# A change to a kernel

A Trainium2 kernel in raw Bass. Each change is traced through the code before it is run; then its result is given, and at the end why.

## The inputs

From the reference program:

~~~python
D_MODEL = 1024
BATCH = 1
SEQ = 256
DEPTH = 2
HEAD_DIM = 64
ROPE_THETA = 10000.0
RET_HEADS = 4
RET_DK = 64
RET_DV = 64
RET_CHUNK = 128
SWA_Q_HEADS = 6
SWA_KV_HEADS = 2
SWA_WINDOW = 128
SWA_BLOCK = 128
MLA_HEADS = 6
MLA_Q_RANK = 384
MLA_KV_RANK = 256
MLA_NOPE = 64
MLA_ROPE = 32
MLA_V = 64
MLA_BLOCK = 128
RET_W = RET_HEADS * RET_DV
SWA_W = SWA_Q_HEADS * HEAD_DIM
MLA_W = MLA_HEADS * MLA_V
D_MIX = RET_W + SWA_W + MLA_W
IN_SIZES = (
    RET_HEADS * RET_DK,
    RET_HEADS * RET_DK,
    RET_W,
    RET_W,
    SWA_Q_HEADS * HEAD_DIM,
    SWA_KV_HEADS * HEAD_DIM,
    SWA_KV_HEADS * HEAD_DIM,
    MLA_Q_RANK,
    MLA_KV_RANK,
    MLA_ROPE,
)
IN_COLS = sum(IN_SIZES)
N_EXPERTS = 16
N_GROUPS = 4
EXPERTS_PER_GROUP = N_EXPERTS // N_GROUPS
TOP_K = 2
D_EXPERT = 256
DEEPNORM_ALPHA = (2 * DEPTH) ** 0.25
DEEPNORM_BETA = (8 * DEPTH) ** -0.25
LN_EPS = 1e-5
RMS_EPS = 1e-6
NEG_INF = -1e30
N_HEADS = 8
N_KV_HEADS = 2
GQA_GROUP = N_HEADS // N_KV_HEADS
def setup_inputs(seed=0):
    out = dict(first_inputs(seed))
    for name, value in second_inputs(seed + 1).items():
        if name != "x":
            out[name + "_2"] = value
    return out
def setup_inputs(seed=0):
    import zlib
    import numpy as np
    out = dict(_drawn_inputs(seed))
    spreads = {}
    factors = {'ret_gn_w': 8.0,
     'swa_sinks': 8.0,
     'mla_q_norm_w': 5.607,
     'mla_kv_norm_w': 5.541,
     'b_gate_2': 8.0,
     'attn_sink_2': 23.925}
    for name, (base, spread) in spreads.items():
        noise = np.random.default_rng([zlib.crc32(name.encode()), seed]).standard_normal(out[name].shape)
        drawn = base * np.exp(spread * noise) if base else spread * noise
        out[name] = __import__('jax').numpy.asarray(drawn.astype(out[name].dtype))
    for name, factor in factors.items():
        out[name] = (out[name] * factor).astype(out[name].dtype)
    return out
~~~

## The kernel

This version passes the check below. Parts that the changes do not touch are left out, as marked.

~~~python
import numpy as np
import concourse.bass as bass
from concourse import mybir
from contextlib import ExitStack
F32 = mybir.dt.float32
F32R = mybir.dt.float32r
I32 = mybir.dt.int32
ACT = mybir.ActivationFunctionType
ALU = mybir.AluOpType
AX = mybir.AxisListType
P = 128
T = 256
NC = T // P
D = 1024
DK = D // P
# ... lines 16 to 27 left out
NE, FE = 16, 256
# ... lines 29 to 34 left out
RING = 3
# ... lines 36 to 63 left out
def _constants():
    f = np.float32
    parts = []
    def put(name, a):
        a = np.ascontiguousarray(a, dtype=f).reshape(P, -1)
        CONST[name] = (sum(p.shape[1] for p in parts), a.shape[1])
        parts.append(a)
    def rotary(theta, d):
        inv = (f(theta) ** (-np.arange(0, d, 2, dtype=f) / f(d))).astype(f)
        ang = np.arange(T, dtype=f)[:, None] * inv[None]
        by_chunk = lambda t: t.reshape(NC, P, d // 2).transpose(1, 0, 2)
        return by_chunk(np.cos(ang)), by_chunk(np.sin(ang))
# ... lines 76 to 92 left out
    common = sum(p.shape[1] for p in parts)
# ... lines 94 to 99 left out
    for w in POOLS:
        lo, hi = np.clip(t - w // 2, 0, T), np.clip(t + w // 2, 0, T)
        s = np.arange(T)[:, None]
        mats.append(np.where((s >= lo) & (s < hi), 1.0 / (hi - lo), 0.0) - (s == t))
    second = np.stack(mats, 1).reshape(NC, P, len(POOLS), T).transpose(1, 0, 2, 3).reshape(P, -1)
    first = np.pad(first, ((0, 0), (0, second.shape[1] - first.shape[1])))
    return np.concatenate([np.concatenate(parts, 1), first, second], 1).astype(f), common, second.shape[1]
# ... lines 107 to 117 left out
def job_table(jobs):
    at, count, release = {}, {}, []
    for n, (name, signal) in enumerate(jobs):
        at.setdefault(name, n)
        count[signal] = count.get(signal, 0) + 1
        release.append((signal, count[signal]))
# ... lines 124 to 131 left out
    def __init__(self, sem, per_layer, first=0):
        self.sem, self.per_layer, self.first = sem, per_layer, first
    def after(self, l, n):
        return l * self.per_layer + (n + self.first)
def program(nc, a, out):
    ctx = ExitStack()
    with ctx:
        def sb(name, shape, dt=F32):
            return ctx.enter_context(nc.sbuf_tensor("sb_" + name, shape, dt))
        def signal(name, per_layer=0, first=0):
            return Signal(ctx.enter_context(nc.semaphore(name)), per_layer, first)
        with ExitStack() as dense:
            ring = lambda name, dt: [dense.enter_context(nc.sbuf_tensor(f"sb_{name}{i}", [P, SLAB], dt)) for i in range(RING)]
            raw, whi, wlo = ring("raw", F32), ring("whi", F32R), ring("wlo", F32R)
        slabs = [sb(f"moe{i}", [P, SLAB]) for i in range(3 * RING)]
        x = sb("x", [P, NC, D])
        op_hi = sb("op_hi", [P, DK, T], F32R)
        op_lo = sb("op_lo", [P, DK, T], F32R)
        lat_hi = sb("lat_hi", [P, 5, T], F32R)
# ... lines 151 to 157 stand in the diff
        rows_of = sb("rows_of", [COLS + 2 * DK * DEPTH, P])
        cols = sb("cols", [P, COLS])
        cur1 = sb("cur1", [P, 7])
        cur2 = sb("cur2", [P, 28])
        sinks = sb("sinks", [P, DEPTH, SWH])
        sinks2 = sb("sinks2", [P, DEPTH, AH])
        nsink = sb("nsink", [P, 2 * AH])
        rbias = sb("rbias", [P, 16])
        poolw = sb("poolw", [P, 4, P])
        half = sb("half", [P, 16])
        rw = sb("rw", [P, DK * NE + 16])
        small = sb("small", [P, 512])
        overflow = sb("overflow", [P, 1], I32)
        pick = sb("pick", [P, 3 * P], F32R)
# ... lines 172 to 176 left out
        unit_work = sb("unit_work", [P, 2 * NC * FE])
        xT = sb("xT", [P, DK, T])
        with ExitStack() as taken:
            xs_hi, xs_lo = (taken.enter_context(nc.sbuf_tensor("sb_" + name, [P, NC, DK, P], F32R)) for name in ("xs_hi", "xs_lo"))
        xT2, sums_of = sb("xT2", [P, DK, T]), sb("sums_of", [P, NC, D])
        in_slot = sb("in_slot", [P, NC, NE, CAP], F32R)
# ... lines 183 to 186 left out
        xg = sb("xg", [P, 2, DK, 8 * CAP])
# ... lines 188 to 230 left out
        normed = proj[:, :, GB:GB + D]
# ... lines 232 to 271 left out
        TPB = 4
        HB, AB = 4, 6
        def by_quarter(ch, h, k):
            return bank[(6, 7, 0, 1)[2 * h + k // 2]][:, (k % 2) * P:(k % 2) * P + P]
        def ybank(ch, n):
            return bank[2 * ch + n]
        def gather_bank(k):
            return bank[(5, 6, 7, 4, 5, 6, 7, 5)[k]]
        def late_bank(k):
# ... lines 281 to 287 stand in the diff
        rw_summed, rw_total, rw_centred = signal("rw_summed"), signal("rw_total"), signal("rw_centred")
        first_hi, first_lo = signal("first_hi"), signal("first_lo")
        part_hi, part_lo = signal("part_hi"), signal("part_lo")
        first_ss, first_rstd = signal("first_ss"), signal("first_rstd")
        moe_in = [signal(f"moe_in{i}", 16 * moe_uses(i)) for i in range(MOE_RING + MOE_FIRST)]
        F = {}
        for name, n, first in (
            ("x_ready", 4, 2), ("cols", 1, 0), ("cur", 1, 0), ("opT", 8, 0), ("op_hi", 4, 0), ("op_lo", 4, 0),
            ("blk_c0", 5, 0), ("proj", 10, 0), ("ss_raw", 4, 0), ("ssq", 1, 0), ("rstd", 1, 0), ("latT", 3, 0),
# ... lines 297 to 308 left out
        ):
            F[name] = signal("f_" + name, n, first)
# ... lines 311 to 320 left out
        ):
            G[name] = signal("g_" + name, n, first)
        final_ss, final_rstd = signal("final_ss"), signal("final_rstd")
        final_scaled, final_a, final_d = signal("final_scaled"), signal("final_a"), signal("final_d")
# ... lines 325 to 328 left out
        def split_hi(act, raw_count, number, slot, first=HALF, second=HALF, parts=(0, 1)):
            for i, (r, h) in enumerate(halves((raw[slot], whi[slot]), first, second)):
                if i not in parts:
                    continue
                if i == 0:
                    act.wait_ge(slab_done.sem, number + 1)
                act.wait_ge(raw_in[slot][i].sem, raw_count)
                nc.scalar.activation(h, r, ACT.Copy).then_inc(hi_made.sem, 1)
        def split_lo(dve, number, slot, first=HALF, second=HALF, parts=(0, 1), on=nc.vector):
            for i, (r, h, o) in enumerate(halves((raw[slot], whi[slot], wlo[slot]), first, second)):
                if i not in parts:
                    continue
                dve.wait_ge(hi_made.sem, number * 2 + (i + 1))
                on.tensor_tensor(o, r, h.bitcast(F32), ALU.subtract).then_inc(lo_made.sem, 1)
        def products(ps, hi, lo, wh, wl, first, last):
            nc.tensor.matmul(ps, hi, wh, start=first, stop=False)
            nc.tensor.matmul(ps, hi, wl, start=False, stop=False)
            return nc.tensor.matmul(ps, lo, wh, start=False, stop=last)
        def moe_done(engine, l, s, layers_ago=0):
            done = F["done_b" if s % 2 else "done_a"]
            engine.wait_ge(done.sem, done.after(l, s // 2 + 1 - layers_ago * (MOE // 2)))
# ... lines 350 to 360 left out
        def _(sp):
# ... lines 362 to 365 left out
            def load(number, slot, pieces, at_once=False):
                if at_once:
                    sp.wait_ge(lo_made.sem, number * 2 + 2)
                for i in (1, 0) if at_once else (0, 1):
                    if not at_once:
                        sp.wait_ge(lo_made.sem, number * 2 + (i + 1))
# ... lines 372 to 387 left out
            for l in range(DEPTH):
# ... lines 389 to 407 left out
                for i, name in enumerate(("ln1_g", "ln1_b")):
                    sp.wait_ge(F["x_ready"].sem, F["x_ready"].after(l, 0))
                    sp.dma_start(table[:, i, :], a[name][bass.ds(l, 1), :].to_broadcast([P, D])).then_inc(F["table"].sem, 16)
# ... lines 411 to 429 left out
                for i in range(RING):
                    number = slab_number(0, S1, l, S1 - RING + i)
                    expert_slab(MOE_FIRST + RAW_SLOT[i], lambda: sp.wait_ge(lo_made.sem, number * 2 + (2 + 2 * RING)))
                for s in range(MOE_FIRST):
                    number = slab_number(0, S1, l, S1_OUT)
                    expert_slab(s, lambda: sp.wait_ge(slab_done.sem, number + (1 + RING)))
                for i in range(RING):
                    number = slab_number(0, S1, l, S1 - RING + i)
                    expert_slab(MOE_FIRST + WHI_SLOT[i], lambda: sp.wait_ge(slab_done.sem, number + (1 + RING)))
                    expert_slab(MOE_FIRST + WLO_SLOT[i], lambda: None)
                expert_slab(MOE_FIRST + XT_SLOT, lambda: sp.wait_ge(F["logit"].sem, F["logit"].after(l, 8)))
                for i, name in enumerate(("ln2_g", "ln2_b")):
                    sp.wait_ge(F["ln1"].sem, F["ln1"].after(l, 4))
                    sp.dma_start(table[:, i, :], a[name][bass.ds(l, 1), :].to_broadcast([P, D])).then_inc(F["table"].sem, 16)
# ... lines 444 to 448 left out
            def ffn(l, j0, w1, w3, w2):
                def up(number, j, u):
                    for h in range(2):
# ... lines 452 to 454 left out
                        load(number + h, slot, up_pieces(l, w1, w3, h, u, slot))
                def down(number, j, u):
                    slot = j % RING
                    v = raw[slot][:, :].rearrange("p (k n) -> p k n", n=D)
                    s = w2[bass.ds(l, 1), bass.ds(u * FE, FE), :].rearrange("l (k p) n -> p (l k) n", p=P)
                    load(number, slot, [(v[:, i:i + 1, :], s[:, i:i + 1, :]) for i in range(2)])
                up(slab_number(BASE2, S2, l, j0), j0, 0)
                with sp.Fori(1, NU2) as u:
                    if j0 == 0:
                        moe_done(sp, DEPTH, last_use(RAW_SLOT[2]), 1)
                    j = u * 3 + (j0 - 1)
                    up(slab_number(BASE2, S2, l, j), j0 + 2, u)
                    down(slab_number(BASE2, S2, l, j + 2), j0 + 4, u - 1)
                j = j0 + 3 * NU2 - 1
                down(slab_number(BASE2, S2, l, j), j, NU2 - 1)
            for l in range(DEPTH):
# ... lines 471 to 477 left out
                sp.dma_start(table[:, :, :].rearrange("p b d -> p (b d)"), a["b_gate_2"][bass.ds(l, 1), :].to_broadcast([P, 2 * D])).then_inc(G["bgate"].sem, 16)
# ... lines 479 to 489 left out
                if l == DEPTH - 1:
                    sp.wait_ge(G["gate_in"].sem, G["gate_in"].after(l, 8))
                    sp.dma_start(table[:, 0, :], a["final_norm_2"].rearrange("(o n) -> o n", o=1).to_broadcast([P, D])).then_inc(block2_in.sem, 16)
                ffn(l, S2_FFN2, a["ffn2_w1_2"], a["ffn2_w3_2"], a["ffn2_w2_2"])
            for ch in range(NC):
                for nh, done in enumerate((final_a, final_d) if ch == 0 else (final_d, final_a)):
                    sp.wait_ge(done.sem, ch + 1)
                    cols_of = slice(512 * nh, 512 * nh + 512)
                    sp.dma_start(out[0, ch * P:ch * P + P, cols_of], normed[:, ch, cols_of]).then_inc(stored.sem, 16)
            sp.wait_ge(stored.sem, 64)
# ... lines 500 to 506 stand in the diff
            pool.sem_inc(F["done_b"].sem, MOE // 2)
            nc.gpsimd.memset(rw[:, DK * NE:], 0.0)
            small_loads = (
                (const[:, P:COMMON], a["constants"][:, P:COMMON]),
                (sinks[:].rearrange("p l h -> p (l h)"), a["swa_sinks"].rearrange("(o l) h -> o (l h)", o=1).to_broadcast([P, DEPTH * SWH])),
                (sinks2[:].rearrange("p l h -> p (l h)"), a["attn_sink_2"].rearrange("(o l) h -> o (l h)", o=1).to_broadcast([P, DEPTH * AH])),
                (rbias[:], a["router_bias"].rearrange("(o n) -> o n", o=1).to_broadcast([P, 16])),
                (rw[:, 0:DK * NE].rearrange("p (k n) -> p k n", k=DK), a["router_w"].rearrange("(k p) n -> p k n", p=P)),
            )
# ... lines 516 to 519 left out
            for name, n in VECTORS1 + VECTORS2 + NORM1:
                pool.dma_start(rows_of[r:r + DEPTH * n, :], a[name].rearrange("l (k p) -> (l k) p", p=P)).then_inc(cols_in.sem, 16)
                r += DEPTH * n
            for dst, src in small_loads:
                pool.dma_start(dst, src).then_inc(small_in.sem, 16)
            pool.wait_ge(small_in.sem, 16 * len(small_loads))
            pool.sem_inc(set_up.sem, 1)
            pool.wait_ge(lo_made.sem, 2 * S1_UQ + 2 * RING)
            pool.dma_start(per_block[:], a["constants"][:, COMMON:COMMON + PER_BLOCK]).then_inc(block_in.sem, 16)
            def rotate(x1, x2, cos, sin, t1, t2):
# ... lines 530 to 532 left out
                pool.drain()
                tt(x1, x1, cos, ALU.mult)
                tt(x2, x2, cos, ALU.mult)
                pool.drain()
                tt(x1, x1, t2, ALU.subtract)
                tt(x2, x2, t1, ALU.add)
                pool.drain()
            def heads(view, h, d, tab, n):
                return view.rearrange("p (h d) -> p h d", d=d)
            for l in range(DEPTH):
# ... lines 543 to 549 left out
                pool.drain()
# ... lines 551 to 563 left out
                pool.drain()
# ... lines 565 to 575 left out
                for n in range(4):
                    if n == 1:
                        for h in range(2):
                            pool.wait_ge(F["xs_hi"].sem, F["xs_hi"].after(l, h + 1))
                            lo, hi = (t[:, 0, 4 * h:4 * h + 4, :] for t in (xs_lo, xs_hi))
                            v = x[:, 0, 512 * h:512 * h + 512].rearrange("p (q j) -> p j q", j=4)
                            nc.gpsimd.tensor_tensor(lo, v, hi.bitcast(F32), ALU.subtract).then_inc(F["xs_lo0"].sem, 1)
                    if n == 2:
                        moe_done(pool, l, last_use(WLO_SLOT[1]))
                        pool.wait_ge(lo_made.sem, 2 * RING + 2 * slab_number(0, S1, l + 1, 1) + 1)
                        split_lo(pool, slab_number(0, S1, l + 1, 1), 1, parts=(1,), on=nc.gpsimd)
# ... lines 587 to 601 left out
            for l in range(DEPTH):
# ... lines 603 to 611 left out
                    rotate(qk[:, :, 0:8], qk[:, :, 8:16], *tabs, *tmp)
                    src = proj[:, ch, AK:AK + 128].rearrange("p (g d) -> p g d", g=AG)
                    for e in range(2):
                        nc.gpsimd.tensor_copy(ak2[:, ch, :, e, :], src)
                pool.drain()
                pool.sem_inc(G["rot"].sem, 1)
                rms(l, 2)
            for ch in range(NC):
                pool.wait_ge(final_ss.sem, ch + 1)
# ... lines 621 to 627 stand in the diff
            def slab_ready(number):
                pe.wait_ge(lo_made.sem, number * 2 + 2 * (1 + RING))
            def tile(slot, n, half, k, c0, width):
                o = (k * n if k < half else HALF + (k - half) * n) + c0
                return whi[slot][:, o:o + width], wlo[slot][:, o:o + width]
            def tile_pair(slot, k):
                return (t[slot][:, :].rearrange("p (i k n) -> p i k n", i=2, n=FE)[:, :, k, :] for t in (whi, wlo))
            def slab(number, slot, n, tiles, dst, opening, closing, c0_signal=None, hi=op_hi, lo=op_lo, before=None, paired=False, first_half=False):
                if not first_half:
                    slab_ready(number)
                for ch in range(NC):
                    for k, t in enumerate(tiles):
# ... lines 640 to 643 left out
                        if first_half and ch == 0 and k == 1:
                            pe.wait_ge(lo_made.sem, number * 2 + (1 + 2 * RING))
                        if first_half and ch == 0 and k == len(tiles) // 2:
                            slab_ready(number)
                        tok = slice(ch * P, ch * P + P)
                        w = tile_pair(slot, k) if paired else tile(slot, n, (len(tiles) + 1) // 2, k, 0, n)
                        i = products(dst(ch), hi[:, t, tok], lo[:, t, tok], *w,
                                     opening and k == 0, closing and k == len(tiles) - 1)
# ... lines 652 to 664 left out
            def slabs_by_chunk(number, slot, dst, c0_signal, before, paired, hi_ready=None):
                for ch in range(NC):
                    for s in range(2):
                        at = (slot + s) % RING
                        if ch == 0:
                            slab_ready(number + s)
# ... lines 671 to 687 left out
                            i.then_inc(slab_done.sem, 1)
                    if ch == 0:
                        i.then_inc(c0_signal.sem, 1)
            def unit_up(number, slot, h_signal, before, paired):
                slab(number, slot, 512, range(0, 4), lambda ch: bank[HB + ch][:, :], True, False, before=before, paired=paired)
                slab(number + 1, (slot + 1) % RING, 512, range(4, 8), lambda ch: bank[HB + ch][:, :], False, True, h_signal, before=before, paired=paired)
            def unit_transposes(S, l, before, n):
                pe.wait_ge(S["a"].sem, S["a"].after(l, 2 * n))
                for f in range(2):
# ... lines 697 to 703 stand in the diff
                    final = m == len(parts) - 1
                    if final and between is not None:
                        between()
# ... lines 707 to 721 stand in the diff
            by_chunk, by_half = ((0, 0), (0, 1), (1, 0), (1, 1)), ((0, 0), (1, 0), (0, 1), (1, 1))
            def units(S, l, base, per_layer, j0, count, n0, before, parts, between=None, paired=True):
                num = lambda j: slab_number(base, per_layer, l, j)
                if l == 0 and j0 == 0:
# ... lines 726 to 738 stand in the diff
                unit_transposes(S, l, 0, n0 + count)
                unit_down(S, l, num(j + 2), (j0 + 4) % RING, n0 + count - 1, by_chunk[2:4])
                unit_down(S, l, num(j + 3), (j0 + 5) % RING, n0 + count, parts, True, last_hi, last_lo, S["y_part"], between=between)
            class Jobs:
                def __init__(self, S, l, release):
                    self.S, self.l, self.release, self.n = S, l, release, 0
                def take(self):
                    n, self.n = self.n, self.n + 1
                    if n >= 4:
                        name, count = self.release[n - 4]
                        wait(self.S, name, self.l, count)
                    return bank[4 + n % 4]
                def done(self, i):
                    i.then_inc(self.S["job"].sem, 1)
            def transposed_tiles(jobs, tiles):
                for o in range(0, len(tiles), 2):
# ... lines 755 to 759 left out
                    jobs.done(i)
            far = []
            for l in range(DEPTH):
                jobs = Jobs(F, l, RELEASE1)
                num = lambda j: slab_number(0, S1, l, j)
# ... lines 765 to 779 left out
                def block1(b, j, before=None, halves=range(2), first_half=False):
                    n = BLOCKS1[b][1]
                    at = 2 * (b % 2)
                    for h in halves:
                        slab(num(j + h), (j + h) % RING, n, range(4 * h, 4 * h + 4), lambda ch: bank[at + ch][:, 0:n],
# ... lines 785 to 791 left out
                else:
                    slabs_by_chunk(num(0), 0, lambda ch: bank[ch][:, :], F["blk_c0"], x_ready((0, DK - 2), (0, DK - 1)), False,
                                   lambda: wait(F, "op_hi", l, 1))
                block1(1, 2)
                pe.wait_ge(cols_in.sem, 16 * (len(VECTORS1) + len(VECTORS2) + len(NORM1)))
# ... lines 797 to 807 left out
                for h in range(2):
                    slab(num(S1_UQ + h), (S1_UQ + h) % RING, 288, range(3), lambda ch: bank[2 + 4 * h + ch][:, 0:288], True, True, None, lat_hi, lat_lo)
                for h in range(2):
                    slab_ready(num(S1_UKV + h))
# ... lines 812 to 827 left out
                def softmax_scores(q, k, group, width):
                    for qc, kc in ((0, 0), (1, 0), (1, 1)):
# ... lines 830 to 832 left out
                        jobs.done(i)
                def probs_transposed(S, group, s, nseg, nh):
                    wait(S, "probs", l, group + 1)
                    for seg in range(nseg):
# ... lines 837 to 839 left out
                        jobs.done(i)
                def head_outputs(pairs, value, probs, tiles):
                    for o in range(0, len(tiles), 2):
# ... lines 843 to 849 left out
                        jobs.done(i)
# ... lines 851 to 857 left out
                for qc, kc in ((0, 0), (1, 0), (1, 1)):
                    both = jobs.take(), jobs.take()
                    for n in range(3):
                        for g, b in enumerate(both):
                            i = nc.tensor.matmul(b[:, n * P:n * P + P], swa_q(2 * n + g, qc), swa_k(2 * n + g, kc), start=True, stop=True)
                            if n == 2:
                                jobs.done(i)
# ... lines 865 to 882 left out
                for pair in range(RH // 2):
# ... lines 884 to 887 left out
                    for e, b in enumerate(both):
                        jobs.done(nc.tensor.matmul(b[:, T:T + P], k[e][:, P:T], q[e][:, P:T], start=True, stop=True))
# ... lines 890 to 900 left out
                jobs.done(i)
                for g in range(2):
# ... lines 903 to 906 left out
                    for seg in range(3):
# ... lines 908 to 910 left out
                        jobs.done(i)
# ... lines 912 to 917 left out
                slab_ready(num(S1_OUT))
                for tiles, ready in (((2, 3), 2), ((0, 1), 5)):
                    wait(F, "mix_lo", l, ready)
                    for ch in range(NC):
                        for t in tiles:
                            tok = slice(ch * P, ch * P + P)
                            i = products(ybank(ch, 0)[:, :], op_hi[:, t, tok], op_lo[:, t, tok], *tile(S1_OUT % RING, 512, 2, t, 0, 512), False, False)
                i.then_inc(slab_done.sem, 1)
                slab(num(S1_OUT + 1), (S1_OUT + 1) % RING, 512, range(4), lambda ch: ybank(ch, 1)[:, :], False, False)
# ... lines 927 to 935 left out
                for ch in range(NC):
                    for nh in range(2):
                        if ch == 0:
                            slab_ready(num(S1_OUT + 2 + nh))
# ... lines 940 to 943 left out
                        for k in range(4):
                            tok = slice(ch * P, ch * P + P)
                            i = products(ybank(ch, nh)[:, :], op_hi[:, 4 + k, tok], op_lo[:, 4 + k, tok],
# ... lines 947 to 973 left out
                def count(out, last):
# ... lines 975 to 977 left out
                count(b[:, NE:2 * NE], before).then_inc(F["ranked"].sem, 1)
                count(bank[5][:, 0:NE], ones).then_inc(F["counted"].sem, 1)
# ... lines 980 to 1007 left out
                done = ("done_a", "done_b")
                def pair_up(p):
# ... lines 1010 to 1013 left out
                    for h in range(2):
                        w = expert_slabs(up_slab(p, h))
                        for k in range(4):
# ... lines 1017 to 1020 left out
                            for e, r in enumerate(streams):
# ... lines 1022 to 1024 left out
                                if k == 3:
                                    i.then_inc(F[done[e]].sem, 1)
# ... lines 1027 to 1037 left out
                    i.then_inc(F["slot"].sem, 1)
# ... lines 1039 to 1053 left out
                def pair_down(p):
# ... lines 1055 to 1058 left out
                    for nh in range(2):
                        if p:
                            wait(F, "y_lo", l, 2 * p - 1 + nh)
                        for f in range(2):
                            for e, r in enumerate(streams):
                                o = D * f + 512 * nh
                                i = nc.tensor.matmul(bank[6 + nh][r, :], pair_aT[:, p % 2, f, CAP * e:CAP * e + CAP], w[e][:, o:o + 512], start=f == 0, stop=f == 1)
                                if f == 1:
                                    i.then_inc(F[done[e] if nh else ("y0_a", "y0_b")[e]].sem, 1)
                def scatter(p, ch, nh):
                    wait(F, "y_lo", l, 2 * p + nh + 1)
                    hi, lo = (y[:, 512 * nh:512 * nh + 512] for y in pair_y[p])
                    to = of_slot[p][:, ch * P:ch * P + P]
                    nc.tensor.matmul(ybank(ch, nh)[:, :], to, hi, start=False, stop=False)
                    i = nc.tensor.matmul(ybank(ch, nh)[:, :], to, lo, start=False, stop=p == PAIRS - 1)
                    if p == PAIRS - 1:
                        i.then_inc(F["y"].sem, 1)
                def all_up(p):
                    if p:
                        wait(F, "aT_out", l, p)
                    for h in range(2):
                        w = expert_slabs(up_slab(p, h))
                        for e in range(2):
# ... lines 1082 to 1085 left out
                            i.then_inc(F[done[e]].sem, 1)
# ... lines 1087 to 1093 left out
                def all_down(p):
                    w = expert_slabs(down_slab(p))
                    wait(F, "aT_out", l, p + 1)
                    for e in range(2):
                        for ch in range(NC):
                            for nh in range(2):
                                for f in range(2):
                                    o = D * f + 512 * nh
                                    i = nc.tensor.matmul(ybank(ch, nh)[:, :], all_aT[:, p % 2, e, f * T + ch * P:f * T + ch * P + P], w[e][:, o:o + 512],
                                                         start=False, stop=p == PAIRS - 1 and e == 1 and f == 1)
                        i.then_inc(F[done[e]].sem, 1)
# ... lines 1105 to 1132 left out
                def general():
# ... lines 1134 to 1148 left out
                    pe.drain()
                    pe.sem_inc(F["y"].sem, 4)
                    pe.sem_inc(F["gathered"].sem, DK)
                    pe.sem_inc(F["slot"].sem, PAIRS)
# ... lines 1153 to 1159 left out
            for l in range(DEPTH):
                jobs = Jobs(G, l, RELEASE2)
                num = lambda j: slab_number(BASE2, S2, l, j)
# ... lines 1163 to 1178 left out
                def pairs_ready(n0, banks=None, part=None):
                    def before(ch, t):
                        if ch == 0 and t % 2 == 0:
                            wait(G, "op_lo", l, n0 + t // 2 + 1)
# ... lines 1183 to 1192 left out
                def block2(b, j, at, before=None):
                    for h in range(2):
                        slab(num(j + h), (j + h) % RING, 512, range(4 * h, 4 * h + 4), lambda ch: bank[at + ch][:, :],
                             h == 0, h == 1, G["q_c0"] if h else None, before=before)
                block2(0, S2_Q, 0, pairs_ready(4, TPB, 2))
                slab(num(S2_KV), S2_KV % RING, 256, range(8), lambda ch: bank[2 + ch][:, 0:256], True, True, G["q_c0"])
# ... lines 1199 to 1204 left out
                def scores2(*segs):
                    for qc, kc in segs:
                        both = jobs.take(), jobs.take()
                        for n in range(4):
                            for g, b in enumerate(both):
# ... lines 1210 to 1212 left out
                                if n == 3:
                                    jobs.done(i)
# ... lines 1215 to 1222 left out
                for o in range(0, 4, 2):
# ... lines 1224 to 1229 left out
                    jobs.done(i)
                def probs2(g):
                    wait(G, "probs", l, g + 1)
                    for seg in range(4):
# ... lines 1234 to 1236 left out
                        jobs.done(i)
# ... lines 1238 to 1240 left out
                for o in range(0, 4, 2):
# ... lines 1242 to 1244 left out
                    jobs.done(i)
# ... lines 1246 to 1250 left out
                pool_branch = lambda nh: slab(num(S2_BR + nh), (S2_BR + nh) % RING, 512, range(4), lambda ch: ybank(ch, nh)[:, :], True, True,
# ... lines 1252 to 1291 left out
                for i in range(4):
                    h, nh = i // 2, i % 2
                    hi, lo = ((lat_hi, lat_lo), (op_hi, op_lo))[h]
# ... lines 1295 to 1306 left out
        def _(act):
# ... lines 1308 to 1314 left out
            def units_hi(S, l, base, per_layer, j0, count, n0, col, more=True, second=lambda: None):
                num = lambda j: slab_number(base, per_layer, l, j)
# ... lines 1317 to 1320 left out
                def silu(u, last_slab, chunks=range(NC)):
                    for ch in chunks:
                        if ch == 0:
                            wait(S, "h_c0", l, u + (n0 + 1))
# ... lines 1325 to 1349 left out
            def operand_hi_c(S, l, n0, banks, order=((0, 0), (0, 1), (1, 0), (1, 1)), hi=op_hi):
                for n, (ch, h) in enumerate(order):
                    wait(S, "opT", l, n0 + n + 1)
                    nc.scalar.activation(hi[:, 4 * h:4 * h + 4, ch * P:ch * P + P], bank[banks + 2 * ch + h][:, :].rearrange("p (k t) -> p k t", k=4),
                                         ACT.Copy).then_inc(S["op_hi"].sem, 1)
            for l in range(DEPTH):
# ... lines 1356 to 1364 left out
                def copies(dst, n0, count0):
                    for n, (d, rows, width) in enumerate(dst):
                        wait(F, "job", l, n0 + n + 1)
                        nc.scalar.activation(d, bank[4 + (n0 + n) % 4][0:rows, 0:width], ACT.Copy).then_inc(F["copied"].sem, 1)
# ... lines 1369 to 1407 left out
                for n, (c0, w) in enumerate(((CQ, 384), (CKV, 256))):
                    for ch in range(NC):
                        act.drain()
# ... lines 1411 to 1459 left out
                act.drain()
# ... lines 1461 to 1478 left out
                def sums_out(ch, nh):
# ... lines 1480 to 1483 left out
                    nc.scalar.activation(sums_of[:, ch, 512 * nh:512 * nh + 512], ybank(ch, nh)[:, :], ACT.Copy).then_inc(F["sums_out"].sem, 1)
# ... lines 1485 to 1538 left out
                with act.Else():
                    act.sem_inc(F["xT2"].sem, 4)
                    for p in range(PAIRS):
# ... lines 1542 to 1546 left out
                        for e, r in enumerate((slice(0, CAP), slice(CAP, P))):
                            parts = bank[5][r, :].rearrange("p (c n e) -> p c n e", c=4, e=NE)[:, 0::3, 0:2, 2 * p + e]
# ... lines 1549 to 1555 left out
            for l in range(DEPTH):
                def squares(stage):
                    for ch in range(NC):
                        act.drain()
                        if stage == 0:
                            wait(G, "x_ready", l, 0)
                        nc.scalar.activation(proj[:, ch, GA:GA + D], x[:, ch, :], ACT.Square, accum_out=ss_raw2[:, ch:ch + 1]).then_inc(G["ss_raw"].sem, 1)
# ... lines 1563 to 1573 left out
                if l == 0:
                    for n in range(4):
# ... lines 1576 to 1583 left out
                        if h == 1:
                            nc.scalar.activation(proj[:, ch, GA:GA + D], x[:, ch, :], ACT.Square, accum_out=ss_raw2[:, ch:ch + 1]).then_inc(G["ss_raw"].sem, 1)
# ... lines 1586 to 1607 left out
                def copies(dst, n0):
                    for n, (d, width) in enumerate(dst):
                        wait(G, "job", l, n0 + n + 1)
                        nc.scalar.activation(d, bank[4 + (n0 + n) % 4][:, 0:width], ACT.Copy).then_inc(G["copied"].sem, 1)
# ... lines 1612 to 1675 left out
            def square(part, ch, o, n, to):
                act.wait_ge(G["x_ready"].sem, G["x_ready"].after(DEPTH - 1, 8 + part))
                act.drain()
# ... lines 1679 to 1688 left out
        def _(dve):
# ... lines 1690 to 1696 left out
            def slab_is_done(number):
                dve.wait_ge(slab_done.sem, number + 1 + RING)
            def units_lo(S, l, base, per_layer, j0, count, n0, col):
                def ahead(j_fixed, u, parts=(0, 1)):
                    split_lo(dve, l * per_layer + u * 3 + (base + j_fixed), j_fixed % RING, parts=parts)
                def activations(u, chunks=range(NC)):
                    for ch in chunks:
                        wait(S, "sg", l, u * 2 + (2 * n0 + ch + 1))
                        stt(out=av[:, ch, :], in0=bank[HB + ch][:, FE:2 * FE], scalar=col(u, ch), in1=sg[:, ch, :],
                            op0=ALU.mult, op1=ALU.mult).then_inc(S["a"].sem, 1)
                def lo_part(n, to=act_lo, hi=act_hi):
                    wait(S, "a_hi", l, n)
                    tt(to.rearrange("p f t -> p (f t)"), bank[AB][:, :],
                       hi.rearrange("p f t -> p (f t)").bitcast(F32), ALU.subtract).then_inc(S["a_lo"].sem, 1)
# ... lines 1711 to 1726 left out
            def operand_lo_c(S, l, n0, banks, order=((0, 0), (0, 1), (1, 0), (1, 1)), hi=op_hi, lo=op_lo):
                for n, (ch, h) in enumerate(order):
                    wait(S, "op_hi", l, n0 + n + 1)
# ... lines 1730 to 1752 left out
            for l in range(DEPTH):
                if l == 0:
                    for h, (made, lo) in enumerate(((first_hi, first_lo), (hi_made, lo_made))):
                        dve.wait_ge(made.sem, 1)
                        tile_of = slice(512 * h, 512 * h + 512)
                        tt(wlo[0][:, tile_of], raw[0][:, tile_of], whi[0][:, tile_of].bitcast(F32), ALU.subtract).then_inc(lo.sem, 1)
# ... lines 1759 to 1767 left out
                dve.drain()
# ... lines 1769 to 1771 left out
                dve.wait_ge(set_up.sem, 1)
                if l == 0:
# ... lines 1774 to 1779 left out
                    dve.drain()
# ... lines 1781 to 1801 left out
                def maxima(group):
                    b = group % 2
                    dve.drain()
# ... lines 1805 to 1809 left out
                    if group < 2:
                        dve.drain()
# ... lines 1812 to 1814 left out
                        dve.drain()
                        tt(by(dsink[:, o:o + 6]), m, ns, ALU.subtract).then_inc(F["negm"].sem, 1)
                def probs(group):
# ... lines 1818 to 1820 left out
                    if group < 2:
                        tt(rsum[:, o:o + 6], rsum[:, o:o + 6], es[:, o:o + 6], ALU.add)
                        dve.drain()
                    nc.vector.reciprocal(rden[:, o:o + 6], rsum[:, o:o + 6])
                    dve.drain()
# ... lines 1826 to 1870 left out
                dve.drain()
                ts(gn[:, 0:8], gn[:, 0:8], 1.0 / HD, None, ALU.mult)
                dve.drain()
                tt(heads(rot1), o, by_head(0), ALU.subtract).then_inc(F["ret_out"].sem, 1)
                dve.drain()
                tt(rot2, rot1, rot1, ALU.mult)
                dve.drain()
                nc.vector.tensor_reduce(gn[:, 8:16], heads(rot2), axis=AX.X, op=ALU.add)
                dve.drain()
# ... lines 1880 to 1882 left out
                dve.drain()
# ... lines 1884 to 1891 left out
                def layer_norm(n0, there, done, between=None, last=None):
                    wait(F, "table", l, 16 * (n0 + 2))
                    for ch in range(NC):
# ... lines 1895 to 1899 left out
                        dve.drain()
                        nc.vector.bn_aggr(mv[:, ch, :], stats[:, ch, :])
                        dve.drain()
# ... lines 1903 to 1907 left out
                        dve.drain()
                        wait(F, "ln_rstd", l, n0 + ch + 1)
# ... lines 1910 to 1912 left out
                        for nh in range(2):
                            v, cols_of = x[:, ch, 512 * nh:512 * nh + 512], slice(512 * nh, 512 * nh + 512)
                            stt(out=v, in0=v, scalar=lrstd[:, ch:ch + 1], in1=table[:, 1, cols_of],
                                op0=ALU.mult, op1=ALU.add).then_inc(F[done].sem, 1)
# ... lines 1917 to 1933 left out
                def token_lo(ch, h):
                    wait(F, "xs_hi", l, 2 * ch + h + 1)
                    lo, hi = (t[:, ch, 4 * h:4 * h + 4, :] for t in (xs_lo, xs_hi))
                    v = x[:, ch, 512 * h:512 * h + 512].rearrange("p (q j) -> p j q", j=4)
                    tt(lo, v, hi.bitcast(F32), ALU.subtract).then_inc(F["xs_lo"].sem, 1)
                wait(F, "routed", l, 1)
                def step(i):
                    dve.drain()
# ... lines 1942 to 1953 left out
                by_chunk = lambda t: t.rearrange("p (c g) -> p c g", c=NC)
# ... lines 1955 to 1964 left out
                dve.drain()
# ... lines 1966 to 1982 left out
                dve.drain()
# ... lines 1984 to 1988 left out
                dve.drain()
# ... lines 1990 to 1996 left out
                def down_lo(p, nh):
                    wait(F, "y_hi", l, 2 * p + nh + 1)
                    hi, lo = (y[:, 512 * nh:512 * nh + 512] for y in pair_y[p])
                    tt(lo, bank[6 + nh][:, :], hi.bitcast(F32), ALU.subtract).then_inc(F["y_lo"].sem, 1)
# ... lines 2001 to 2048 left out
            for l in range(DEPTH):
# ... lines 2050 to 2059 left out
                def mean_squares(stage):
                    wait(G, "ss_raw", l, 2 * stage + 2)
                    ts(ss2, ss_raw2[:, 0:2], 1.0 / D, RMS_EPS, ALU.mult, ALU.add).then_inc(G["ss"].sem, 1)
                def ffn_residual(run, last_slab, order, parts):
                    for m in parts:
# ... lines 2065 to 2070 left out
                        stt(out=v, in0=ybank(ch, nh)[:, :], scalar=0.5, in1=v, op0=ALU.mult, op1=ALU.add).then_inc(G["x_ready"].sem, 1)
                by_chunk, by_half = ((0, 0), (0, 1), (1, 0), (1, 1)), ((0, 0), (1, 0), (0, 1), (1, 1))
                column = lambda u, ch: rms2[:, ch:ch + 1]
                num = lambda j: slab_number(BASE2, S2, l, j)
# ... lines 2075 to 2100 left out
                def gate_in(b):
                    for ch in range(NC):
# ... lines 2103 to 2107 left out
                        stt(out=proj[:, ch, GA + o:GA + o + 512], in0=bank[(2 if b % 2 == 0 else 0) + ch][:, :], scalar=rms2[:, ch:ch + 1],
                            in1=table[:, o // D, o % D:o % D + 512], op0=ALU.mult, op1=ALU.add).then_inc(G["gate_in"].sem, 1)
# ... lines 2110 to 2117 left out
                def maxima(g):
                    dve.drain()
# ... lines 2120 to 2122 left out
                    dve.drain()
# ... lines 2124 to 2126 left out
                    dve.drain()
                    tt(by(dsink[:, o:o + 8]), m, ns, ALU.subtract).then_inc(G["negm"].sem, 1)
                def probs(g):
# ... lines 2130 to 2132 left out
                    dve.drain()
                    nc.vector.reciprocal(rden[:, o:o + 8], rsum[:, o:o + 8])
                    dve.drain()
# ... lines 2136 to 2185 left out
                def summed(nh):
                    dve.drain()
# ... lines 2188 to 2218 left out
                if l < DEPTH - 1:
# ... lines 2220 to 2222 left out
                    number = num(S2 - 1)
# ... lines 2224 to 2234 left out
            for m in range(4):
# ... lines 2236 to 2239 left out
                dve.drain()
                scaled(m // 2, m % 2)
                if m == 2:
                    squared(1)
                    ts(ss2[:, 0:1], ss_raw2[:, 0:1], 1.0 / D, RMS_EPS, ALU.mult, ALU.add).then_inc(final_ss.sem, 1)
            squared(3)
            stt(out=ss2[:, 1:2], in0=ss_raw2[:, 2:3], scalar=1.0 / D, in1=ss2[:, 1:2], op0=ALU.mult, op1=ALU.add).then_inc(final_ss.sem, 1)
# ... lines 2247 to 2266 left out
~~~

## The check

Each version is built for the chip and then run in the instruction-level simulator with its race detector on. The run must end, and the outputs must be finite and agree with the reference within bounds. A version can fail by a data race, a semaphore race, a deadlock, NaN or inf, wrong values, a read of memory that it has not written, or a refusal by the build. The simulator fills memory that was never written with NaN and refuses most reads of bytes that still belong to an earlier tile.

## Change 1, to the kernel above

~~~diff
--- before.py
+++ after.py
@@ -151,7 +151,6 @@
         lat_lo = sb("lat_lo", [P, 5, T], F32R)
         act_hi, act_lo = lat_hi[:, 0:2, :], lat_lo[:, 0:2, :]
         last_hi, last_lo = lat_hi[:, 2:4, :], lat_lo[:, 2:4, :]
-        zero = sb("zero", [1, 512], F32R)
         const = sb("const", [P, COMMON])
         per_block = sb("per_block", [P, PER_BLOCK])
         table = sb("table", [P, 2, D])
@@ -281,7 +280,7 @@
             return bank[(6, 7, 6)[k] if k < 3 else 5]
         x_in = [signal(f"x_in{ch}") for ch in range(NC)]
         ident_in, block_in, block2_in = signal("ident_in"), signal("block_in"), signal("block2_in")
-        cols_in, small_in, zero_set, set_up = signal("cols_in"), signal("small_in"), signal("zero_set"), signal("set_up")
+        cols_in, small_in, set_up = signal("cols_in"), signal("small_in"), signal("set_up")
         stored = signal("stored")
         raw_in = [[signal(f"raw_in{i}_{half}") for half in range(2)] for i in range(RING)]
         hi_made, lo_made, slab_done = signal("hi_made"), signal("lo_made"), signal("slab_done")
@@ -500,7 +499,7 @@
         @block.gpsimd
         def _(pool):
             nc.gpsimd.memset(half[:], -0.5)
-            nc.gpsimd.memset(zero[:].bitcast(F32), 0.0).then_inc(zero_set.sem, 1)
+            pool.drain()
             pool.sem_inc(lo_made.sem, 2 * RING)
             pool.sem_inc(slab_done.sem, RING)
             pool.sem_inc(F["done_a"].sem, MOE // 2)
@@ -621,7 +620,6 @@
                 nc.gpsimd.tensor_tensor(rms2[:, ch:ch + 1], ss2[:, ch:ch + 1], half[:, 0:1], ALU.pow).then_inc(final_rstd.sem, 1)
         @block.tensor
         def _(pe):
-            pe.wait_ge(zero_set.sem, 1)
             pe.wait_ge(ident_in.sem, 16)
             def wait(S, name, l, n):
                 pe.wait_ge(S[name].sem, S[name].after(l, n))
@@ -697,7 +695,7 @@
                     for ch in range(NC):
                         i = nc.tensor.transpose(bank[AB][:, f * T + ch * P:f * T + ch * P + P], av[:, ch, f * P:f * P + P], ident)
                 i.then_inc(S["aT"].sem, 1)
-            def unit_down(S, l, number, slot, n, parts, closing=False, hi=act_hi, lo=act_lo, ends=None, done=True, between=None):
+            def unit_down(S, l, number, slot, n, parts, closing=False, hi=act_hi, lo=act_lo, ends=None, done=True, between=None, opening=False):
                 pe.wait_ge(S["a_lo"].sem, S["a_lo"].after(l, n))
                 slab_ready(number)
                 for m, (ch, nh) in enumerate(parts):
@@ -707,15 +705,11 @@
                     for k in range(2):
                         tok = slice(ch * P, ch * P + P)
                         i = products(ybank(ch, nh)[:, :], hi[:, k, tok], lo[:, k, tok],
-                                     *tile(slot, D, 1, k, 512 * nh, 512), False, closing and k == 1)
+                                     *tile(slot, D, 1, k, 512 * nh, 512), opening and k == 0, closing and k == 1)
                     if ends is not None and not final:
                         i.then_inc(ends.sem, 1)
                 if done:
                     i.then_inc(slab_done.sem, 1)
-            def open_sums():
-                for ch in range(NC):
-                    for nh in range(2):
-                        nc.tensor.matmul(ybank(ch, nh)[:, :], zero[0:1, 0:P], zero[0:1, :], start=True, stop=False)
             def open_residual(ch, halves_of=range(2)):
                 for nh in halves_of:
                     nc.tensor.matmul(ybank(ch, nh)[:, :], c("alpha"), x[:, ch, 512 * nh:512 * nh + 512], start=True, stop=False)
@@ -726,13 +720,15 @@
                     slabs_by_chunk(num(0), 0, lambda ch: bank[HB + ch][:, :], S["h_c0"], before, paired)
                 else:
                     unit_up(num(j0), j0 % RING, S["h_c0"], before, paired)
-                open_sums()
                 unit_transposes(S, l, 0, n0 + 1)
-                with pe.Fori(1, count - 1) as u:
+                def middle(u, opening=False):
                     j = u * 3 + (j0 - 1)
                     unit_up(num(j), (j0 + 2) % RING, S["h_c0"], None, paired)
-                    unit_down(S, l, num(j + 2), (j0 + 4) % RING, u + n0, by_chunk)
+                    unit_down(S, l, num(j + 2), (j0 + 4) % RING, u + n0, by_chunk, opening=opening)
                     unit_transposes(S, l, 0, u + (n0 + 1))
+                middle(1, True)
+                with pe.Fori(2, count - 1) as u:
+                    middle(u)
                 j = j0 + 3 * count - 4
                 unit_up(num(j), (j0 + 2) % RING, S["h_c0"], None, paired)
                 unit_down(S, l, num(j + 2), (j0 + 4) % RING, n0 + count - 1, by_chunk[0:2], done=False)
~~~

### Trace

1. The diff, hunk by hunk.
 - SBUF: `zero` [1, 512] F32R is removed. Tensors allocated after it move down by 2048 bytes per partition.
 - Signals: `zero_set` is removed from the declaration.
 - Pool prologue: the `zero` memset and its `then_inc(zero_set.sem, 1)` go, and `pool.drain()` stands in their place.
 - PE prologue: `pe.wait_ge(zero_set.sem, 1)` goes.
 - `unit_down`: new keyword `opening=False`. The start flag becomes `opening and k == 0`. `open_sums`, four zero matmuls with `start=True` on banks 0 to 3, is removed.
 - `units`: the `open_sums()` call goes. The loop body becomes `middle(u, opening=False)`, called once as `middle(1, True)` and then under `Fori(2, count - 1)`.

2. Allocation. The space needed falls, so the removal cannot overflow SBUF. The shift is 512 × 4 = 2048 bytes, a multiple of every element size, so operand alignment is kept. One semaphore fewer is also harmless. In the printed code `zero` is used only in its memset and in `open_sums`, and both are gone. `zero_set` is used in three places, all removed.

3. Pool prologue. The stream is now `memset(half)`, `drain`, `sem_inc(lo_made, 2 * RING)` = 6, `sem_inc(slab_done, RING)` = 3, and then the `done_a` and `done_b` increments. Question: did anything depend on the removed increment to know that `half` was complete? Formerly the increment belonged to the `zero` memset, not to the `half` memset. A printed reader of `half` is the Pool `ALU.pow` operation with `half[:, 0:1]`. Each Q7 core handles its own partitions of both instructions, and the drain waits for the engine to go idle. The PSUM page of the Trainium skill names the drain as the place to hang a standalone barrier, because it waits for full idleness. So `half` is complete before the following increments, and this access is no weaker than before.

4. Can the drain deadlock? It waits only for earlier Pool work, which is one memset with no semaphore wait. It completes, and the 6 and 3 initial credits are then posted. SP, PE and ACT waits that need those credits are delayed briefly. No wait stands in front of the drain, so no cycle forms.

5. Semaphore race. Did `pe.wait_ge(zero_set.sem, 1)` order the Pool credits against PE's own increments of `slab_done`? The old increment was attached to an instruction issued before the four `sem_inc` lines, so it proved nothing about them. PE's first slab wait is on `lo_made` in the form `number * 2 + 2 * (1 + RING)`, which is 8 for slab 0. Those 8 are 6 from Pool plus 2 from the splits, so it still needs the Pool credit. The `slab_done` and `done_a` credits had no ordering from the removed wait. That set of orderings is unchanged.

6. Start flags in `unit_down`. With `opening=True` and `by_chunk` = (0,0), (0,1), (1,0), (1,1), the banks from `bank[2 * ch + n]` are 0, 1, 2, 3. For each part, k = 0 calls `products(..., True, False)`:
 - matmul 1, `hi` × `wh`, has `start=True`.
 - matmul 2, `hi` × `wl`, has `start=False`.
 - matmul 3, `lo` × `wh`, has `start=False`.

 For k = 1 `opening and k == 0` is False, so all three accumulate. Each output is 128 partitions by 512 fp32, one full bank. Question: could the start on one part clear the sums of another? The zero region is the 2 KiB bank times the quadrants written, as the PSUM page of the Trainium skill states. The four parts are in four banks, so each start clears only its own bank. All 512 columns are overwritten, so no stale data or unset bit is left.

7. Numeric equality. Formerly the bank held 0 and the first product was added to it. Now the first product overwrites. The sum is the same apart from a signed zero.

8. Unit indices by hand, with j0 = 0 and n0 = 0.
 - Unit 0 goes up from `num(0)`, then `unit_transposes(..., 1)`.
 - `middle(1, True)`: j = 3 - 1 = 2. Up takes slabs 2 and 3 at slot 2, which equals (j0 + 2) % 3 = 2. Down takes slab 4 at slot 4 % 3 = 1 and waits `a_lo` at n = 1. Transposes use n = 2.
 - u = 2: j = 5. Up takes slabs 5 and 6 at slot 2. Down takes slab 7 at slot 1 with n = 2. Transposes use n = 3.
 - Last loop trip, u = count - 2: j = 3·count - 7, down n = count - 2, transposes n = count - 1.
 - Tail: j = 3·count - 4, up of the last unit, down with n = count - 1.

 The sequence equals the old `Fori(1, count - 1)`, with its first trip peeled. SP order is slabs 0, 1, then 2, 3, 4, then 5, 6, 7, the same as PE order.

9. Peeling with a small count. If count were 2, `middle(1, True)` would run and consume slabs 2 to 4 before the tail consumed them again. SP's loop is `Fori(1, NU2)`, and the value of NU2 is in lines left out. With count at least 4 the peel is exact; at exactly 3 `Fori(2, 2)` is an empty range. Nothing printed gives a small count. The dynamic loop with a peeled tail suggests several units, but this is a residual doubt.

10. Integer against loop register. `middle(1, True)` passes a plain integer to `num` and `S.after`. The tail uses integer expressions in the same functions, and `after` is plain arithmetic, `l * self.per_layer + (n + self.first)`. The local `j` in `middle` does not clash with the later `j`. Both `unit_up` and `unit_down` take their slots from `j0`, not from `u`.

11. Bank reuse. Who last read banks 0 to 3 before the new first write? In layer work these include DVE reads such as `ffn_residual` with `in0=ybank(ch, nh)`, which increment `x_ready`. Question: can the new opening overtake a reader that `open_sums` did not? The old zero matmuls came directly after unit 0's up and before `unit_transposes`. The new first write comes after unit 0's transposes, unit 1's up, the `a_lo` wait and `slab_ready`. PE matmuls run in program order, so the write is strictly later behind a superset of waits. Unit up uses banks 4 and 5 (HB) and the transposes use bank 6 (AB), so nothing between needs banks 0 to 3 opened.

12. Does any accumulation now lack its start? Printed non-opening writes to `ybank` in block 1 belong with `open_residual`, which keeps `start=True`. The pool branch slab passes True, so it starts itself. The tail `unit_down` calls use `opening=False` after `middle(1, True)` has opened all four banks, split as `by_chunk[0:2]` and `[2:4]`, and then `parts`. Both FFN runs enter through `units`, so each run opens once. `middle(u)` inside the Fori defaults to False and never resets the sums.

13. Legality. The opening matmul uses the F32R operands that already ran as accumulating ones, and `slab` uses the same `products` form with a start. `pool.drain()` is an existing call on that engine.

14. Weighing. The riskiest new access is the start matmul on banks 0 to 3 in `middle(1, True)`. It is closed by the later PE position behind `pe.wait_ge(S["a_lo"].sem, ...)` and by `opening and k == 0` covering each full bank once. The doubts left are the unseen unit count and any unseen caller of `open_sums`. The forecast is that the version ends with the same sums and passes.

Verdict before the run: it passes the check (chance of passing: 91 in 100).

### Result

The version passed the check.

## Why change 1 passed

A near version failed with a data race:

~~~text
RaceCondition: Single-core race (core 0)
READ(sb_half) without proper synchronization with prior op WRITE(sb_half) which is Pool instruction #5, but this READ is only synchronized with Pool instructions through #4.
Prior Instruction I-902 :  PL Memset out=[dt.float32@sb_half_set:[[16, 128], [1, 16]]] mode=Const constant=3204448256 
Current Instruction I-931 :  PL TensorTensor wait:S[f_ssq]>=1 out=[dt.float32@sb_small_set+4:[[512, 128], [1, 4]]] in=[dt.float32@sb_small_set:[[512, 128], [1, 4]], dt.float32@sb_half_set:[[16, 128], [1, 4]]] op=AluOpType.pow  update:S[f_rstd]++1
~~~

From that version to this one:

~~~diff
--- before.py
+++ after.py
@@ -500,4 +500,5 @@
         def _(pool):
             nc.gpsimd.memset(half[:], -0.5)
+            pool.drain()
             pool.sem_inc(lo_made.sem, 2 * RING)
             pool.sem_inc(slab_done.sem, RING)
~~~

The easiest place to break was `half`. `nc.gpsimd.memset(half[:], -0.5)` carries no increment, and a later Pool `pow` reads it.

In the passing kernel before the change, the `zero` memset issued next carried `.then_inc(zero_set.sem, 1)`, and PE executed `pe.wait_ge(zero_set.sem, 1)`. PE work feeding back to the Pool wait on `f_ssq` likely carried that completion to the reader. The change removes both ends.

The near version differs only in lacking `pool.drain()`. Its message names the pair: Memset I-902 writes `sb_half`, and TensorTensor I-931, waiting on `S[f_ssq]>=1`, reads it. The write is Pool #5 while the read is synchronized only through #4. With the drain, the memset is finished before the `lo_made` credit and every later Pool instruction.

The rule comes from the message: Pool program order alone does not cover this read of an earlier Pool write. The PSUM page of the Trainium skill states that a drain waits for the engine to go fully idle.

The sums hold because `opening and k == 0` starts each of banks 0 to 3 once in the peeled `middle(1, True)`. The same page limits each clear to its own 2 KiB bank. Behaviour on a chip is not run.

The trace in hindsight. The forecast was right. Step 3 decided it: it found that `half` had no increment of its own and closed the read with the drain, though it did not trace the old protection through `zero_set`, PE and `f_ssq`.

Step 8 is false in "Up takes slabs 2 and 3 at slot 2". `unit_up` puts the second slab in `(slot + 1) % RING`, so slab 2 is in slot 2 and slab 3 in slot 0; likewise slab 5 is in slot 2 and slab 6 in slot 0.

Step 5's value 8 for the first slab rests on left-out calls, since `first_half` can wait for 7 first. Step 12's claim about both FFN runs also rests on left-out calls. The pass settles, for the simulator, step 9's doubt about a small unit count and step 14's about another caller of `open_sums`.

To carry over. When a change removes an instruction whose semaphore increment follows an unsignalled Pool write, find every later reader of that write and check that a drain or another wait still covers it.
